# A change to a kernel

A Trainium2 kernel in raw Bass. Each change is traced through the code before it is run; then its result is given, and at the end why.

## The inputs

From the reference program:

~~~python
D_MODEL = 1024
BATCH = 1
SEQ = 512
DEPTH = 1
D_MIX = D_MODEL
D_S5 = D_MIX // 2
S5_GROUP = 16
N_S5_GROUPS = D_S5 // S5_GROUP
S5_STATE = 64
D_GDN = D_MIX - D_S5
GDN_HEAD_DIM = 128
N_GDN_HEADS = D_GDN // GDN_HEAD_DIM
CONV_WIDTH = 4
CHUNK = 64
D_IN = D_S5 + 4 * D_GDN + 2 * N_GDN_HEADS
N_EXPERT_GROUPS = 4
EXPERTS_PER_GROUP = 8
N_EXPERTS = N_EXPERT_GROUPS * EXPERTS_PER_GROUP
TOP_K_IN_GROUP = 2
D_EXPERT = D_MODEL // 4
N_MOD = 6
EPS = 1e-6
POOL_WIDTH = D_MODEL // 2
POOL_GROUPS = 4
POOL_GROUP_DIM = POOL_WIDTH // POOL_GROUPS
POOL_WINDOWS = (2, 4, 8, 16)
LRU_WIDTH = D_MODEL
LRU_HEADS = 16
LRU_HEAD_DIM = LRU_WIDTH // LRU_HEADS
RG_C = 8.0
IN_COLS = POOL_WIDTH + 2 * LRU_WIDTH + 2 * D_MODEL
N_GROUPS = 4
EXP_PER_GROUP = 4
N_EXP = N_GROUPS * EXP_PER_GROUP
TOP_K = 2
D_EXPERT_2 = D_MODEL // 2
_drawn_inputs = setup_inputs
def setup_inputs(seed=0):
    out = dict(first_inputs(seed))
    for name, value in second_inputs(seed + 1).items():
        if name != "x":
            out[name + "_2"] = value
    return out
def setup_inputs(seed=0):
    import zlib
    import numpy as np
    out = dict(_drawn_inputs(seed))
    spreads = {}
    factors = {'norm1_g': 4.548,
     'norm2_g': 3.514,
     'lam_re': 200.0,
     'lam_im': 3.611,
     'log_step': 3.437,
     's5_b_re': 6.56,
     's5_b_im': 21.31,
     's5_c_re': 4.607,
     's5_c_im': 21.588,
     'w_glu': 4.769,
     'b_glu': 55.818,
     'gdn_norm_g': 5.109,
     'norm1_g_2': 3.65,
     'pool_scale_2': 4.949,
     'conv_b_2': 2.999,
     'rg_b_r_2': 32.185,
     'rg_b_i_2': 8.0,
     'norm2_g_2': 2.743,
     'router_group_b_2': 5.149,
     'router_expert_b_2': 24.968,
     'norm_f_g_2': 22.9}
    for name, (base, spread) in spreads.items():
        noise = np.random.default_rng([zlib.crc32(name.encode()), seed]).standard_normal(out[name].shape)
        drawn = base * np.exp(spread * noise) if base else spread * noise
        out[name] = jnp.asarray(drawn.astype(out[name].dtype))
    for name, factor in factors.items():
        out[name] = (out[name] * factor).astype(out[name].dtype)
    return out
~~~

## The kernel

This version passes the check below. Parts that the changes do not touch are left out, as marked.

~~~python
from contextlib import ExitStack
import concourse.bass as bass
from concourse import mybir
F32 = mybir.dt.float32
I32 = mybir.dt.int32
U32 = mybir.dt.uint32
ALU = mybir.AluOpType
ACT = mybir.ActivationFunctionType
AX = mybir.AxisListType
P = 128
T = 512
NT = T // P
D = 1024
KD = D // P
HALF = 512
# ... lines 16 to 18 left out
CH = 64
NH = 4
G16 = 16
NS5 = 16
# ... lines 23 to 51 left out
class Experts:
    def __init__(self, tag, NE, NG, EG, HV, F, runs, slots, early, later, router, bias, gu, dn, gate, x_rows, y_rows,
# ... lines 54 to 61 left out
        tiles = [x for x, k in runs for _ in range(k)]
        self.base = [P // 4 * tiles.index(x) for x in range(NE)]
        self.cap = [P // 4 * tiles.count(x) for x in range(NE)]
        assert self.cap[F:] == sorted(self.cap[F:], reverse=True)
        self.wide = [sum(1 for c in self.cap[F:] if c >= 32 * k) for k in (2, 3, 4)]
        self.NP = (len(tiles) + 3) // 4
        rows = [tiles[4 * i:4 * i + 4] for i in range(self.NP)]
        self.units = [(x, v) for row in rows for x in dict.fromkeys(row) if x < F for v in range(HV)][0:NU]
        self.steps, self.last, self.ups, self.downs = [], [], [], []
        count = 0
        for row in rows:
# ... lines 73 to 75 left out
        self.last = [0] * len(self.units)
        for row in rows:
# ... lines 78 to 182 left out
def token_mixer(nc, m, d, s5, g):
    with ExitStack() as ctx:
# ... lines 185 to 188 left out
        to_row, back, states, y_ps = ps[:, 4:8, :], ps[:, 4, :], ps[:, 5:7, :], ps[:, 7, :]
# ... lines 190 to 198 left out
        free, state = s5.c_pow[:].rearrange("p i r c -> p (i r c)"), s5.x[:]
# ... lines 200 to 212 left out
        both = m.qkv[:, 0:8, :].rearrange("p k n -> p (k n)").rearrange("p (h t n) -> p h t n", h=NH, t=NT)
# ... lines 214 to 231 left out
        cmr, cx, w_ev, upd, done, zs = (sem(n) for n in ("cmr", "cx", "wev", "upd", "done", "zs"))
        vk, vk_ev, xs, vals, val_ev = (sem(n) for n in ("vk", "vkev", "xs", "vals", "valev"))
        vp, vn_r, so, s_r, oo, o_ev, o_sq, o_q = (sem(n) for n in ("vp", "vnr", "so", "sr", "oo", "oev", "osq", "oq"))
        orec, oroot, o_n, o_tr, fin = (sem(n) for n in ("orec", "oroot", "on", "otr", "fin"))
        b_rows, g_cols = m.big[0:NADA, 0:HALF], m.big[0:KD, 1536:1664]
        part = m.big[:, 2560:3584].rearrange("p (r n) -> p r n", r=2)
        fold = m.big[:, 3840:3968]
        bin_t = m.big[:, 3968:6016].rearrange("p (i r c) -> p i r c", i=NS5, r=2)
        eye2, by_row = m.big[:, 6016:6080], m.big[:, 6080:6096].rearrange("p (q r) -> p q r", r=4)
        shift, scale = m.big[:, 6096:6104], m.big[:, 6104:6112]
        squares_of_x = m.big[:, 7168:8192]
        x_n = m.big[:, 12288:14336].rearrange("p (r n) -> p r n", r=2)
        b_rep = m.spare.rearrange("p (i r c) -> p i r c", i=NS5, r=2)
        g_row, scale2 = m.mods[:, 2 * D:3 * D], m.mods[:, 4 * D:5 * D]
        late_rows = [m.mods[:, 4096:4608], m.mods[:, 3072:3584]]
        late_mods = [m.mods[:, 4096:6144], m.mods[:, 2048:4096]]
        late_bank = [ps[:, 7, :], ps[:, 6, :]]
        c_bc = m.mods[:, 3584:3840].rearrange("p (k n) -> p k n", k=KD)
        sc = m.mods[:, 4608:4928].rearrange("p (n i) -> p n i", n=20)
        c_act, skip = m.mods[:, 4928:4936], m.mods[:, 4936:4952]
        sel = m.mods[:, 4952:4960].rearrange("p (a b) -> p a b", a=2)
        ms, rstd = m.mods[:, 4960:4964], m.mods[:, 4964:4968]
        (STEP, XR, RHO1, TH, K, R, HS, SN, BRE, BIM, DEN, CR, CI, RHO, TURN, T3, T0, T1, T2, T4) = \
            (sc[:, n, :] for n in range(20))
        x_ps, tp = ps[:, 4:6, :], ps[:, 6:8, :]
        par, const, c_done, cb_done, fold_ready = sem("par"), sem("const"), sem("cact"), sem("cbc"), sem("fold")
        ev, pool_own, rows_ready, c_in = sem("ev"), sem("pool"), sem("rowsin"), sem("cin")
        lam_a, lam_v = sem("lama"), sem("lamv")
        folded, squared, inverse, rooted, scaled, columns, scale_in, turned, a_out, a_done = \
            (sem(f"n1_{n}") for n in ("folded", "sq", "inv", "root", "scaled", "cols", "scale", "tr", "out", "done"))
        skip_in, skip_ps, skip_out, bin_in, bin_turned, bin_out, taps_in, taps_ps, taps_r, perm_own, padded = \
            (sem(n) for n in ("skipin", "skip", "skipout", "bin", "bturn", "bout", "tin", "tps", "tapsr", "perm", "pad"))
        bias_in, g_in, mod_st, mods_in = m.late_sems
        mod_ev, scale2_r, rows_st, shift_in, gate_in = (sem(n) for n in ("modev", "scale2", "rowsst", "shin", "gatein"))
        of_pair = lambda ap: ap.rearrange("p (n h) -> p n h", h=G16)
        by_lag = lambda ap, lags: ap.rearrange("p i (k h) -> p i k h", k=lags)
        def product_of(eng, n):
            if n % 4 == 3:
                m.stream.wait_used(eng, IN0 + n // 4)
            else:
                eng.wait_ge(mm, n // 4 * 3 + n % 4 + 1)
        half_t = [slice(0, HALF // 2), slice(HALF // 2, HALF)]
        quarter = lambda ap: ap.rearrange("p (k n) -> p k n", k=4)
        first_slot, second_slot = (m.ring[:, (IN0 + n) % RING, :] for n in (1, 2))
        b_of = quarters(m.a_t)
        t1, t2, t4, s1 = (quarter(first_slot[:, n * D:(n + 1) * D]) for n in range(4))
        s2, s4 = (quarter(second_slot[:, n * D:(n + 1) * D]) for n in range(2))
        t3 = b_of[0, 1]
        v_rows = second_slot[:, 2 * D:4 * D].rearrange("p (n t) -> p n t", n=4)
        rows_at = {3: (v_rows[:, 0:2, :], v_rows[:, 2:4, :]), 4: (m.z_t[:, 0:2, :], m.z_t[:, 2:4, :])}
        both_p = lambda bank: ps[:, bank, :].rearrange("p (b t) -> p b t", b=2)
        def block_of(q, a, b):
            w = m.ring[:, (IN0 + q) % RING, :].rearrange("p (k n) -> p k n", k=KD)
            return w[:, 4 * b:4 * b + 4, 2 * a * P:2 * (a + 1) * P]
        def multiplied(eng, q, what):
            if what == "p4":
                m.stream.wait_used(eng, IN0 + q)
            else:
                eng.wait_ge(mm, 9 + 6 * (q - 3) + ("p1", "p2", "p5", "p6", "p3", "p7").index(what) + 1)
        def added_up(eng, q, what):
            eng.wait_ge(x_out, 8 + 7 * (q - 3) + ("c11", "u2", "u4", "c12", "u3", "c22", "c21").index(what) + 1)
        def moved_out(eng, q, what):
            eng.wait_ge(rows, 4 + ((3, "p1"), (4, "p1"), (4, "p5")).index((q, what)) + 1)
        def summed(eng, q, what):
            names = [(3, n) for n in ("t1", "s1", "t2", "s2", "s4", "t4", "s3", "t3")] + [(4, n) for n in ("s1", "s2", "s4", "s3")]
            eng.wait_ge(perm_own, 16 + names.index((q, what)) + 1)
        with nc.Block() as block:
            @block.sync
            def _(sp):
                sp.dma_start(m.par[:, 0:KD], d["cols"][:, 0:KD]).then_inc(c_in, 16)
                sp.dma_start(m.par[:, KD:], d["cols"][:, KD:]).then_inc(par, 16)
                sp.dma_start(m.x[:], d["x"]).then_inc(m.x_in, 16)
                m.stream.load(sp, ADA0, IN0 + RING)
                sp.wait_ge(m.x_in, 16)
                for k in range(2):
                    sp.dma_start(d["y_rows"][k * T:(k + 1) * T].rearrange("(t p) n -> p t n", p=P), m.x[:]).then_inc(finite, 16)
                m.stream.load(sp, IN0 + RING, LATE[0])
                m.stream.load(sp, LATE[2], LATE[2] + 1)
                multiplied(sp, 4, "p3")
                sp.wait_ge(conv, 12)
                m.stream.load(sp, LATE[1], LATE[1] + 1)
                m.stream.wait_used(sp, IN0 + 4)
                sp.wait_ge(done, 16)
                m.stream.load(sp, LATE[0], LATE[0] + 1)
                m.stream.load(sp, LATE[3], LATE[7])
                m.stream.load(sp, OUT0, OUT0 + 2)
                m.stream.load(sp, LATE[7], LATE[7] + 1)
                sp.wait_ge(mod_ev, 2)
                for c in (2, 3, 0, 1):
                    sp.dma_start(d["mod_rows"][1:2, c * HALF:(c + 1) * HALF], late_rows[1][32 * c:32 * c + 1, :]).then_inc(rows_st, 16)
                sp.wait_ge(rows_st, 64)
                sp.wait_ge(scale2_r, 2)
                sp.dma_start(m.mods[:, 3 * D:4 * D], d["mod_rows"][1, D:2 * D].partition_broadcast(P)).then_inc(shift_in, 16)
                sp.dma_start(m.mods[:, 2 * D:3 * D], d["mod_rows"][1, 0:D].partition_broadcast(P)).then_inc(gate_in, 16)
                sp.wait_ge(finite, 32)
                sp.wait_ge(shift_in, 16)
                sp.wait_ge(gate_in, 16)
            @block.gpsimd
            def _(pool):
                st = Steps(pool, pool_own)
                pool.memset(m.ones[:], 1.0).then_inc(const, 1)
                st.link(pool.memset(m.strip[:], 0.0))
                st.link(pool.memset(m.strip[:, 31:32], 1.0))
                st.link(pool.memset(m.ident[:], 0.0))
                pool.affine_select(out=m.ident[:], in_=m.ident[:], compare_op=ALU.not_equal, fill=1.0, base=0,
                                   pattern=[[-1, P]], channel_multiplier=1).then_inc(const, 1)
                st.link(pool.memset(fold, 0.0))
                for g in range(4):
                    pool.memset(fold[32 * g:32 * g + 1, :], 1.0).then_inc(fold_ready, 1)
                    pool.wait_ge(fold_ready, g + 1)
                pool.iota(m.t_row[:], [[1, T]], base=0, channel_multiplier=0,
                          allow_small_or_imprecise_dtypes=True).then_inc(const, 1)
                st.link(pool.memset(m.tri[:], 1.0))
                st.link(pool.affine_select(out=m.tri[:], in_=m.tri[:], compare_op=ALU.is_gt, fill=0.0, base=0,
                                           pattern=[[1, P]], channel_multiplier=-1))
                st.link(pool.memset(m.upto[:], 1.0))
                st.link(pool.affine_select(out=m.upto[:], in_=m.upto[:], compare_op=ALU.is_ge, fill=0.0, base=0,
# ... lines 349 to 422 left out
            def _(dve):
                st = Steps(dve, own)
                tt, ts, stt = dve.tensor_tensor, dve.tensor_scalar, dve.scalar_tensor_tensor
                taps = at(m.par, "conv_w")
                a, b, c, e = (buf[:, n, :] for n in range(4))
                pairs = lambda ap: ap.rearrange("p (i n) -> p i n", i=4)
                def scan(q):
                    four = slice(4 * q, 4 * q + 4)
                    cs, sn = s5.cos[:, four, :], s5.sin[:, four, :]
                    s_re, s_im = pairs(states[:, 0, :]), pairs(states[:, 1, :])
# ... lines 433 to 456 left out
                def convolve(n):
                    o, z = tap_sum(n), ps[:, n % 4, :] if n < 8 else v_rows[:, n - 8, :]
                    w = lambda k: taps[:, 4 * n + k:4 * n + k + 1]
                    dve.wait_ge(term, n + 1)
                    st.link(stt(o[:, 1:], z[:, :T - 1], w(2), o[:, 1:], ALU.mult, ALU.add))
                    st.link(stt(o[:, 2:], z[:, :T - 2], w(1), o[:, 2:], ALU.mult, ALU.add))
                    stt(o[:, 3:], z[:, :T - 3], w(0), o[:, 3:], ALU.mult, ALU.add).then_inc(conv, 1)
# ... lines 464 to 524 left out
                bb = [bin_t[:, :, r, 48:64] for r in range(2)]
                tb = s5.x[:, 0, 0:256].rearrange("p (n h) -> p n h", h=G16)
                for r, (x, y, op) in enumerate(((br, bi, ALU.subtract), (bi, br, ALU.add))):
                    st.link(tt(bb[r], x, over(CR, G16), ALU.mult))
                    st.link(tt(tb, y, over(CI, G16), ALU.mult))
                    st.link(tt(bb[r], bb[r], tb, op))
                def times_power(to, re, im, k, minus):
                    st.link(tt(to(0), re, over(pr(k), G16), ALU.mult))
                    st.link(tt(tb, im, over(pi(k), G16), ALU.mult))
                    st.link(tt(to(0), to(0), tb, ALU.subtract))
                    st.link(tt(to(1), re, over(pi(k), G16), ALU.mult))
                    st.link(tt(tb, im, over(pr(k), G16), ALU.mult))
# ... lines 537 to 539 left out
                for k in (3, 2, 1):
                    end = times_power(lambda r: bin_t[:, :, r, G16 * (3 - k):G16 * (4 - k)], bb[0], bb[1], k, False)
# ... lines 542 to 546 left out
                dve.tensor_copy(skip[:], tp[:, 0, 0:NS5]).then_inc(skip_out, 1)
                for r in range(2):
                    st.link(dve.tensor_copy(by_lag(b_rep[:, :, r, :], 4), bb[r].unsqueeze(2).to_broadcast([P, NS5, 4, G16])))
# ... lines 550 to 562 left out
                c_lag = lambda k: (lambda r: s5.c_pow[:, :, r, G16 * k:G16 * (k + 1)])
                st.link(ts(s5.c_pow[:, :, 0, 0:G16], cr, 1.0, None, ALU.mult))
                st.link(ts(s5.c_pow[:, :, 1, 0:G16], ci, -1.0, None, ALU.mult))
# ... lines 566 to 576 left out
                st.link(tt(s5.cos, rows_of(m.t_row[:, 0:P], NS5), over(s5.turn4[:], P), ALU.mult))
# ... lines 578 to 587 left out
                st.link(tt(s5.taps, over(skip[:], CH), rows_of(eye2, NS5), ALU.mult))
                dve.wait_ge(taps_ps, 2)
                lags = tp[:, 0:2, :].rearrange("p b (i c) -> p (b i) c", c=CH)
                for j in range(4):
                    o = s5.taps[:, :, G16 * j:CH]
                    end = stt(o, lags[:, :, 0:CH - G16 * j], sel[:, 0, j:j + 1], o, ALU.mult, ALU.add)
# ... lines 594 to 677 left out
                def update(i):
# ... lines 679 to 681 left out
                    if lv < 5:
                        both = xx[:, t].rearrange("p x h n -> p (x h n)")
                        tt(both, both, b, ALU.subtract).then_inc(done, 1)
                    else:
                        tt(xx[:, t, 1], xx[:, t, 1], h4(b[:, 256:512]), ALU.subtract).then_inc(done, 1)
                        dve.wait_ge(done, i + 1)
# ... lines 688 to 711 left out
                def scan_out(q):
                    dve.wait_ge(sig, q + 1)
                    tt(m.y_t[:, q, :].rearrange("p (n j) -> p n j", j=4), by_time(m.u_t[:, q, :]), by_time(buf[:, q, :]), ALU.mult)\
# ... lines 715 to 775 left out
                for c in range(8):
# ... lines 777 to 781 left out
                    if c == 0:
# ... lines 783 to 785 left out
                        dve.tensor_copy(state[:, 1, :], ps[:, 1, :]).then_inc(s_r, 1)
# ... lines 787 to 790 left out
                    if 0 < c < 7:
                        dve.wait_ge(s_r, c)
                        st.link(tt(h4(state[:, (c + 1) % 2, :]), h4(state[:, c % 2, :]), over(g.gl[:, a, 4 * t:4 * t + 4], P), ALU.mult))
# ... lines 794 to 797 left out
                        tt(state[:, (c + 1) % 2, :], state[:, (c + 1) % 2, :], ps[:, 1, :], ALU.add).then_inc(s_r, 1)
# ... lines 799 to 825 left out
            def _(act):
                def channels_out(q):
                    product_of(act, q)
                    act.activation(m.u_t[:, q, :].rearrange("p (j n) -> p j n", j=4),
                                   ps[:, q, :].rearrange("p (n j) -> p j n", j=4), ACT.Copy).then_inc(copied, 1)
                def rows_out(q):
                    act.wait_ge(to_rows, 4)
                    act.activation(m.u_t[:, q, :].rearrange("p (i n) -> p i n", i=4), to_row[:, :, q * P:(q + 1) * P], ACT.Copy)\
# ... lines 834 to 847 left out
                def gelu(q):
                    act.wait_ge(y_mm, q + 1)
                    act.activation(m.u_t[:, q, :], y_ps, ACT.Gelu_apprx_tanh).then_inc(gel, 1)
                def back_out(q):
                    act.wait_ge(to_ch, q + 1)
                    act.activation(m.u_t[:, q, :], back, ACT.Copy).then_inc(ch, 1)
# ... lines 854 to 893 left out
                def bin_copy(b):
                    act.wait_ge(bin_turned, b + 1)
                    act.activation(s5.b_in[:, 4 * b:4 * b + 4, :, :].rearrange("p i r s -> p (i r s)"), tp[:, b % 2, :], ACT.Copy)\
# ... lines 897 to 1058 left out
            def _(pe):
# ... lines 1060 to 1108 left out
                    if q == 3:
                        bank_free(11)
                    else:
                        added_up(pe, 3, "c21")
                    summed(pe, q, "s2")
                    block_product(3, s2, t2).then_inc(mm, 1)
                def p3(q):
                    moved_out(pe, q, "p1")
                    summed(pe, q, "s4")
                    block_product(0, s4, b_of[1, 1]).then_inc(mm, 1)
                def p7(q):
                    added_up(pe, q, "c11")
                    summed(pe, q, "s3")
                    summed(pe, 3, "t3")
                    block_product(1, block_of(q, 1, 0), t3).then_inc(mm, 1)
                def p4(q):
                    added_up(pe, q, "u2" if q == 3 else "c12")
                    m.stream.free(block_product(3 if q == 3 else 0, block_of(q, 1, 1), t4), IN0 + q)
                def turn_rows(q):
                    pe.wait_ge(copied, q + 1)
                    if q == 0:
                        pe.wait_ge(taps_r, 1)
                        pe.wait_ge(gd, 3)
                    for j in range(4):
                        for r in range(4):
                            s = slice(32 * r, 32 * r + 32)
                            last = pe.matmul(to_row[:, r, q * P:(q + 1) * P], s5.perm[s, j, :], m.u_t[s, q, j * P:(j + 1) * P],
                                             start=(j == 0), stop=(j == 3))
                    last.then_inc(to_rows, 1)
                def inputs(q):
                    pe.wait_ge(rows, 4)
                    if q:
                        pe.wait_ge(rotated, q)
                    for i in range(4):
                        n = slice(i * P, (i + 1) * P)
                        for r in range(2):
                            for g in range(2):
                                s = slice(CH * g, CH * g + CH)
                                last = pe.matmul(states[s, r, n], s5.b_in[s, 4 * q + i, r, :], m.u_t[s, q, n], start=True, stop=True)
                    last.then_inc(bu, 1)
                def outputs(q):
                    pe.wait_ge(x_out, 2 * q + 2)
                    if q:
                        pe.wait_ge(gel, q)
                    for i in range(4):
                        n = slice(i * P, (i + 1) * P)
                        for g in range(2):
                            s = slice(CH * g, CH * g + CH)
                            pe.matmul(y_ps[s, n], s5.taps[s, 4 * q + i, :], m.u_t[s, q, n], start=True, stop=False)
                        for r in range(2):
                            for g in range(2):
                                s = slice(CH * g, CH * g + CH)
                                last = pe.matmul(y_ps[s, n], s5.c_pow[s, 4 * q + i, r, G16:5 * G16], s5.x[s, r, n],
                                                 start=False, stop=(r == 1))
                    last.then_inc(y_mm, 1)
                def turn_back(q):
                    pe.wait_ge(gel, q + 1)
                    if q:
                        pe.wait_ge(ch, q)
                    for j in range(4):
                        for i in range(4):
                            last = pe.matmul(back[32 * i:32 * i + 32, j * P:(j + 1) * P], s5.of_time[:, j, :], m.u_t[:, q, i * P:(i + 1) * P],
                                             start=True, stop=True)
                    last.then_inc(to_ch, 1)
                def chunk_ends():
                    pe.wait_ge(gv, 2)
                    pe.matmul(ps[:, 5, 64:80], m.upto[:], G, start=True, stop=True)
                    pe.matmul(ps[:, 5, 80:96], m.same[:], G, start=True, stop=True)
                    for a in range(2):
                        last = pe.matmul(ps[:, 5, 96 + 16 * a:112 + 16 * a], m.same[:, CH * a:CH * a + 1].to_broadcast([P, P]), G,
                                         start=True, stop=True)
                    last.then_inc(gc, 1)
                def add_squares(n):
                    o = slice(32 * (n % 4), 32 * (n % 4) + 32)
                    pe.wait_ge(sqd, n + 1)
                    if n < 4:
                        pe.wait_ge(ch, 4)
                    pe.matmul(ps[o, 4, :], m.strip[:, 31 - n // 4:63 - n // 4], sq[:, n % 4, :], start=(n < 4), stop=(n >= 4))\
                      .then_inc(ssum, 1)
                def spread(n):
                    o, c = slice(32 * (n % 4), 32 * (n % 4) + 32), 32 * (n % 4) + n // 4
                    pe.wait_ge(root, 1)
                    if n >= 4:
                        pe.wait_ge(normed, 4)
                    pe.matmul(ps[:, 4 + n % 4, :], m.ident[o, c:c + 1].to_broadcast([32, P]), length[o, :], start=True, stop=True)\
                      .then_inc(lens, 1)
                def score(t):
                    ba, bb, bc = (4, 5, 6) if t % 2 == 0 else (7, 2, 3)
# ... lines 1197 to 1226 left out
                def first(i):
# ... lines 1228 to 1234 left out
                    if lv > 1:
                        pe.wait_ge(done, i - 3)
# ... lines 1237 to 1241 left out
                def second(i):
                    lv, t = steps[i]
                    pe.wait_ge(w_ev, i + 1)
                    if i >= 3:
                        pe.wait_ge(done, i - 2)
# ... lines 1247 to 1264 left out
                def values(t):
# ... lines 1266 to 1269 left out
                    elif t == 1:
                        pe.wait_ge(done, 20)
# ... lines 1272 to 1283 left out
                def glu(lo, hi):
                    w = m.ring[:, GLU0 % RING, 0:2048].rearrange("p (k n) -> p k n", k=4)
                    for n in range(lo, hi):
# ... lines 1287 to 1292 left out
                        last = pe.matmul(ps[:, 4 + q % 2, :], w[:, k, q * P:(q + 1) * P], m.u_t[:, k, :], start=(k == 0), stop=(k == 3))
# ... lines 1294 to 1297 left out
                def recall(c):
# ... lines 1299 to 1303 left out
                    for h in range(NH):
                        n = slice(h * P, (h + 1) * P)
                        last = pe.matmul(ps[:, 2 + c % 2, n], both[:, h, t, P * a:P * a + P], state[:, c % 2, n], start=True, stop=True)
# ... lines 1307 to 1332 left out
                        last = pe.transpose(ps[:, 7, n], o_tok[:, t % 2, n], m.ident[:])
                    last.then_inc(o_tr, 1)
                def mixed(q, lo, hi):
                    if lo == 4:
                        m.stream.wait(pe, OUT0 + q)
                        pe.wait_ge(o_q, 6 + q)
                        pe.wait_ge(fin, 2)
                    w = m.ring[:, (OUT0 + q) % RING, :].rearrange("p (k n) -> p k n", k=KD)
                    for k in range(lo, hi):
                        if k < 4:
                            pe.wait_ge(yout, k + 1)
                        pe.matmul(ps[:, 2 + q, :], m.y_t[:, k, 0:P], w[:, k, :], start=(k == 4), stop=(k == 3))
                def columns_of(n):
                    pe.wait_ge(ev, n + 1)
                    for j in range(4):
                        last = pe.matmul(ps[:, 3, 4 * n + j:4 * n + j + 1], part[:, n % 2, j * P:(j + 1) * P], fold[:, 0:1],
                                         start=True, stop=True)
                    last.then_inc(folded, 1)
                    if n == 3:
                        pe.matmul(ps[:, 3, 16:24], g_cols, m.ident[0:KD, 0:KD], start=True, stop=True).then_inc(columns, 1)
                def skip_rows():
                    pe.wait_ge(perm_own, 16)
                    pe.wait_ge(skip_in, 1)
                    for j in range(4):
                        last = pe.matmul(tp[:, 0, 0:NS5], s5.perm[:, j, :], m.big[:, 6080:6096], start=(j == 0), stop=(j == 3))
                    last.then_inc(skip_ps, 1)
                def turn_bin(b):
                    pe.wait_ge(bin_in, 1)
                    pe.wait_ge(skip_out, 1)
                    if b >= 2:
                        pe.wait_ge(bin_out, b - 1)
                    for i in range(4 * b, 4 * b + 4):
                        for r in range(2):
                            for g in range(2):
                                s, o = slice(CH * g, CH * g + CH), CH * (2 * (i % 4) + r)
                                last = pe.matmul(tp[s, b % 2, o:o + CH], bin_t[s, i, r, :], m.ident[s, s], start=True, stop=True)
                    last.then_inc(bin_turned, 1)
                def taps_of(b):
                    pe.wait_ge(taps_in, 1)
                    pe.wait_ge(bin_out, b + 3)
                    for i in range(8 * b, 8 * b + 8):
                        for r in range(2):
                            for g in range(2):
                                s, o = slice(CH * g, CH * g + CH), CH * (i % 8)
                                last = pe.matmul(tp[s, b, o:o + CH], b_rep[s, i, r, :], s5.c_pow[s, i, r, 0:CH], start=(r == 0), stop=(r == 1))
                    last.then_inc(taps_ps, 1)
                def turn(t):
                    pe.wait_ge(scaled, t + 1)
                    for h in range(2):
                        if t:
                            pe.wait_ge(a_out, 2 * t - 1 + h)
                        for k in range(4):
                            c = 4 * h + k
                            last = pe.transpose(x_ps[:, h, k * P:(k + 1) * P], x_n[:, t % 2, c * P:(c + 1) * P], m.ident[:])
                        last.then_inc(turned, 1)
                def modulation(n):
                    m.stream.wait(pe, ADA0 + n)
                    if n >= 2:
                        pe.wait_ge(ev, n - 1)
                    w = m.ring[:, n % RING, :].rearrange("p (k n) -> p k n", k=KD)
                    for k in range(KD):
                        g = slice(32 * (k % 4), 32 * (k % 4) + 32)
                        last = pe.matmul(ps[g, n % 2, :], c_bc[:, k, :], w[:, k, :], start=(k < 4), stop=False)
                    for a4 in range(4):
                        g, cols = slice(32 * a4, 32 * a4 + 32), slice(a4 * P, (a4 + 1) * P)
                        last = pe.matmul(ps[g, n % 2, cols], m.ident[0:NADA, n:n + 1].to_broadcast([NADA, 32]), b_rows[:, cols],
                                         start=False, stop=True)
                    m.stream.free(last, ADA0 + n)
                def late_part(i):
                    h, j = i // 4, i % 4
                    m.stream.wait(pe, LATE[i])
                    if i == 0:
                        pe.wait_ge(vk_ev, 24)
                    if i == 4:
                        pe.wait_ge(val_ev, 8)
                    w = m.ring[:, LATE[i] % RING, :].rearrange("p (c k n) -> p c k n", c=4, k=2)
                    for k in range(2):
                        for c in range(4):
                            o = slice(32 * c, 32 * c + 32)
# ... lines 1412 to 1585 left out
def mix_and_route(nc, m, c, chunk0, gate, scale, shift, g_src, mixer, ctx, x):
# ... lines 1587 to 1614 left out
    slots, both, oh = sb("slots", [P, NT, NE]), sb("both", [P, NT, NE]), sb("oh", [P, NT, 2, NE])
# ... lines 1616 to 1622 left out
    gex, one, iot = c.gex, c.one, c.iot
# ... lines 1624 to 1669 left out
    def gpsimd(pool):
        if mixer is not None:
            merge.gpsimd(pool)
        for ap, pat, base, chan in ((iot[:], [[1, 32]], 0, 0), (iot_m[:], [[1, 32]], -64, 0),
                                    (row_of[:].rearrange("p (q a b) -> p q a b", q=4, a=8), [[32, 4], [1, 8], [8, 4]], 0, 0),
                                    (ids[:], [[P, NT], [T, 2]], -8192, 1), (e_col[:], [[0, 1]], 0, 1),
# ... lines 1676 to 1839 left out
    def vector(dve):
# ... lines 1841 to 1985 left out
        for b in range(2):
            s, two = slice(NT * b, NT * b + NT), slice(2 * b, 2 * b + 2)
            st.link(tt(roh[:, s, :], rows_of(row_of[:], NT), over(flat(lo2[:, two, :]), P), ALU.is_equal))
            st.link(tt(joh[:, s, :], rows_of(iot[:, 0:NS], NT), over(flat(job2[:, two, :]), NS), ALU.is_equal))
            tt(joh[:, s, :], joh[:, s, :], over(flat(ids[:, two, :]), NS), ALU.mult).then_inc(hot, 1)
# ... lines 1991 to 1994 left out
    def token_lists(dve):
# ... lines 1996 to 1998 left out
        st.link(ts(dest[:, 0, :], pt, T - 0.5 - 8192.0, -float(T), ALU.is_gt, ALU.mult))
# ... lines 2000 to 2007 left out
def gather(pool, m, c, i):
    to = m.y_t[:].rearrange("p k n -> p (k n)").rearrange("p (b n) -> p b n", b=4)[:, i % 2, :]
    pool.indirect_dma_start(to, None, c.x_rows, bass.IndirectOffsetOnAxis(c.token[:, i:i + 1], 0), bounds_check=T - 1,
                            oob_is_err=False).then_inc(c.got[i % 2], 16)
def experts(nc, m, c, tail_of, ctx, x):
# ... lines 2013 to 2071 left out
    def gpsimd(pool):
        def scatter(i):
            pool.wait_ge(ya, i + 1)
            pool.wait_ge(yd, i + 1)
            pool.indirect_dma_start(c.y_rows, bass.IndirectOffsetOnAxis(c.dest[:, i:i + 1], 0),
                                    out_at(i), None, bounds_check=2 * T - 1, oob_is_err=False)\
# ... lines 2078 to 2264 left out
def overflow(nc, m, c, x, ctx):
# ... lines 2266 to 2279 left out
    def tiles(eng, body, before, behind=None):
# ... lines 2281 to 2288 left out
    def sync(sp):
# ... lines 2290 to 2312 left out
        tiles(sp, body, before, behind)
    def gpsimd(pool):
# ... lines 2315 to 2321 left out
        def body(i):
# ... lines 2323 to 2325 left out
            pool.indirect_dma_start(xg, None, c.x_rows, bass.IndirectOffsetOnAxis(idx[:], 0),
                                    bounds_check=T - 1, oob_is_err=False).then_inc(got, 16)
# ... lines 2328 to 2331 left out
            pool.indirect_dma_start(c.y_rows, bass.IndirectOffsetOnAxis(to[:], 0), ysb, None,
                                    bounds_check=2 * T - 1, oob_is_err=False).then_inc(stored, 16)
            pool.wait_ge(stored, i * 16 + 16)
        tiles(pool, body, before)
        pool.memset(to[:], 0).then_inc(x.complete, 1)
    def tensor(pe):
# ... lines 2338 to 2367 left out
        tiles(pe, body, before)
    def scalar(act):
# ... lines 2370 to 2389 left out
        tiles(act, body, before)
    def vector(dve):
# ... lines 2392 to 2412 left out
        tiles(dve, body, before, behind)
# ... lines 2414 to 2422 left out
    row = m.x[:, t, :]
# ... lines 2424 to 2446 left out
    row = m.x[:, t, q * HALF:(q + 1) * HALF]
# ... lines 2448 to 2455 left out
def combine_and_store(nc, m, c, x, ctx, d):
# ... lines 2457 to 2462 left out
    g_in, done, own, sq, inv, root, scaled, fin_a, fin_v, stored, most, last = \
        (sem(n) for n in ("g", "done", "own", "sq", "inv", "root", "z", "fina", "finv", "stored", "most", "last"))
# ... lines 2465 to 2481 left out
    def scalar(act):
        for t in range(NT):
            for q in range(2):
                act.wait_ge(done, 2 * t + q + 1)
# ... lines 2486 to 2499 left out
    def vector(dve):
        st = chain
        stt, ts, tt = dve.scalar_tensor_tensor, dve.tensor_scalar, dve.tensor_tensor
        def scale(t, q):
            if t == 0:
                dve.wait_ge(g_in, 16)
            dve.wait_ge(done, 2 * t + q + 1)
# ... lines 2507 to 2518 left out
        for t in range(NT):
            for q in range(2):
                add_half(dve, m, x, t, q, last, most, done)
# ... lines 2522 to 2530 left out
def second_mixer(m, d):
    s = Shared()
    tiles = lambda lo, n: m.big[:, lo:lo + n * T].rearrange("p (n t) -> p n t", n=n)
    s.lru, s.gate, s.pool, s.pool_y = tiles(0, 8), tiles(4096, 8), tiles(8192, 4), tiles(10240, 4)
    s.heads = m.big[:, 12288:13312].rearrange("p (a b c) -> p a b c", a=2, b=8)
    s.pool_w = m.big[:, 13312:13824].rearrange("p (a b) -> p a b", a=4)
    s.merge_gate = [s.gate[:, q, :] for q in range(8)] + [m.mods[:, q * T:(q + 1) * T] for q in range(6)]
    s.merge_gate += [m.big[:, 12288 + q * T:12288 + (q + 1) * T] for q in range(2)]
# ... lines 2539 to 2548 left out
def combine_and_project(nc, m, c, x, ctx, d, s):
# ... lines 2550 to 2564 left out
    part = lambda n: m.mods[:, n * T:(n + 1) * T]
    xc = m.mods[:, 0:2 * T].rearrange("p (b t) -> p b t", b=2)
    r, i_, mu, inv_ = (part(n) for n in range(2, 6))
    w2, w3 = (m.big[:, 12288 + n * T:12288 + (n + 1) * T] for n in range(2))
# ... lines 2569 to 2572 left out
    taps = at(m.par, "conv_w2")
# ... lines 2574 to 2602 left out
    two = lambda ap: [quarter(ap[:, 0:HALF]), quarter(ap[:, HALF:D])]
    heads_at = m.big[:, 12288:13312]
    late_mods = [two(m.mods[:, n * D:(n + 1) * D]) for n in (3, 4, 5)]
    pooled_at = [[quarter(s.pool_y[:, n + p, :]) for p in range(2)] for n in (0, 2)]
    s_at = {1: late_mods, 2: [two(par_at)] + pooled_at, 3: late_mods, 4: [two(par_at)] + pooled_at, 5: late_mods,
            6: [two(m.mods[:, n * D:(n + 1) * D]) for n in range(3)],
            7: [two(par_at), two(heads_at), two(m.mods[:, 3 * D:4 * D])],
            8: [two(m.mods[:, 4 * D:5 * D]), two(m.mods[:, 5 * D:6 * D]), [quarter(s.pool[:, n, :]) for n in (0, 1)]]}
    both_p = lambda bank: pz[:, bank, :].rearrange("p (b t) -> p b t", b=2)
    side_by_side = m.big[:, 0:8192].rearrange("p (g n t) -> p g n t", g=2, n=8)
    gate_rows = [s.gate[:, 2 * n:2 * n + 2, :] for n in range(4)] + \
                [m.mods[:, 2 * n * T:(2 * n + 2) * T].rearrange("p (b t) -> p b t", b=2) for n in range(3)] + \
# ... lines 2615 to 2848 left out
    def gpsimd(pool):
# ... lines 2850 to 2876 left out
        def average(g):
# ... lines 2878 to 2881 left out
            for k in range(g + 1):
                h = 1 << k
                st.link(pool.tensor_copy(dst[:, 0:h], src[:, 0:h]))
                st.link(pool.tensor_tensor(dst[:, h:], src[:, h:], src[:, :T - h], ALU.add))
# ... lines 2886 to 2916 left out
    def vector(dve):
# ... lines 2918 to 2979 left out
        def taps_of(n, late):
            o, q = xc[:, n % 2, :], s.lru[:, n, :]
            w = lambda k: taps[:, 4 * n + k:4 * n + k + 1]
            if late:
                st.link(stt(o[:, 2:], q[:, :T - 2], w(1), o[:, 2:], ALU.mult, ALU.add))
                stt(o[:, 3:], q[:, :T - 3], w(0), o[:, 3:], ALU.mult, ALU.add).then_inc(conv, 1)
            else:
                st.link(ts(o, q, w(3), at(m.par, "conv_b2")[:, n:n + 1], ALU.mult, ALU.add))
                st.link(stt(o[:, 1:], q[:, :T - 1], w(2), o[:, 1:], ALU.mult, ALU.add))
# ... lines 2989 to 3048 left out
class Merge:
    def __init__(self, m, c, s, sem, ps, a0, a1):
        self.m, self.s, self.ps = m, s, ps
        self.mm, self.added, self.moved, self.weights, self.done, self.own = \
            (sem(f"mg{n}") for n in ("mm", "add", "out", "sum", "done", "own"))
# ... lines 3054 to 3068 left out
        self.sums = {("a", u): [pairs(a0), pairs(a1)] for u in range(2)}
# ... lines 3070 to 3091 left out
    def rows_done(self, eng, t, k):
        eng.wait_ge(self.done, 3 * (k // 4) + 1 + (k % 4) // 2 * (1 + t // 2))
# ... lines 3094 to 3126 left out
        last = self.part(pe, w, u, 3, self.block(w, u, 1, 1), t[4])
# ... lines 3128 to 3140 left out
    def scalar(self, act):
        for w, u in self.moves:
            self.multiplied(act, w, u, "p1")
            if (w, u) == ("a", 1):
                act.wait_ge(self.done, 3)
# ... lines 3146 to 3164 left out
    def vector(self, dve):
# ... lines 3166 to 3176 left out
        def gated(w, u, r, n):
            rows = self.sums[w, u][r][:, :, n]
            st.link(tt(rows, rows, self.gates[w][2 * u + r][:, :, n], ALU.mult))
            if w == "b":
                tt(rows, rows, self.sums["a", u][r][:, :, n], ALU.add).then_inc(self.done, 1)
# ... lines 3182 to 3228 left out
        c.gex, c.one, c.iot = keep("gex", [P, NT, c.NG]), keep("one", [P, 10, NT]), keep("iot", [P, 32])
# ... lines 3230 to 3260 left out
def program(nc, d):
    with ExitStack() as ctx:
# ... lines 3263 to 3265 left out
        d["x_rows"] = nc.dram_tensor("x_rows", (T, D), F32, kind="Internal").ap()
        d["x_rows2"] = nc.dram_tensor("x_rows2", (T, D), F32, kind="Internal").ap()
        d["y_rows"] = nc.dram_tensor("y_rows", (2 * T, D), F32, kind="Internal").ap()
# ... lines 3269 to 3278 left out
        m.ident, m.ones, m.tri = sb("ident", [P, P]), sb("ones", [P, P]), sb("tri", [P, P])
        masks = sb("masks", [P, D])
        m.upto, m.same = masks[:, 0:P], masks[:, P:2 * P]
        m.level = masks[:, 2 * P:8 * P].rearrange("p (n k) -> p n k", n=6)
        m.gate2 = masks[:]
        m.t_row = sb("t_row", [P, T])
# ... lines 3285 to 3322 left out
        m.y_t = m.a_t = sb("y_t", [P, KD, T])
        with ExitStack() as mixer:
            keep = lambda name, shape: mixer.enter_context(nc.sbuf_tensor(name, shape, F32))
            m.gates, m.strip = keep("gates", [P, NT * 8]), keep("strip", [P, 64])
            tiles = lambda lo, n: m.big[:, lo:lo + n * T].rearrange("p (n t) -> p n t", n=n)
            m.u_t, m.qkv, m.z_t = tiles(0, 4), tiles(2048, 12), tiles(8192, 4)
            with ExitStack() as scan:
                keep = lambda name, shape: scan.enter_context(nc.sbuf_tensor(name, shape, F32))
                s5 = Shared()
                s5.c_pow, s5.x = keep("s5_c_pow", [P, NS5, 2, 5 * G16]), keep("s5_x", [P, 2, T])
                s5.power, s5.rho4 = keep("s5_power", [P, 2, 4, NS5]), keep("s5_rho4", [P, NS5])
                s5.turn4, s5.half_pi = keep("s5_turn4", [P, NS5]), keep("s5_half_pi", [P, 1])
                s5.of_time, s5.fold8 = keep("s5_of_time", [P, 4, 32])[:], keep("s5_fold8", [P, 8])
                s5.w_pad = s5.x[:, 1, 0:256].rearrange("p (k n) -> p k n", k=KD)
                s5.perm = m.big[:, 6656:7168].rearrange("p (j c) -> p j c", j=4)
                s5.taps = m.big[:, 7168:8192].rearrange("p (i c) -> p i c", i=NS5)
                s5.b_in = m.big[:, 8192:10240].rearrange("p (i r s) -> p i r s", i=NS5, r=2)
                s5.cos = m.big[:, 10240:12288].rearrange("p (i n) -> p i n", i=NS5)
                s5.sin = m.big[:, 12288:14336].rearrange("p (i n) -> p i n", i=NS5)
                g = Shared()
                g.col, g.gl = keep("dr_col", [P, 11, NT * NH]), keep("dr_gl", [P, 2, NT * NH])
                m.both_stages = ExitStack()
                m.mix_ps = m.both_stages.enter_context(nc.psum_tensor("mix_ps", [P, 8, HALF], F32))
                token_mixer(nc, m, d, s5, g)
        clear_semaphores(nc, m.phase_sems)
        s = second_mixer(m, d)
        moe(nc, m, m1, OUT0, mod(2), mod(4), mod(3), None, None, lambda *a: combine_and_project(*a, d, s))
        clear_semaphores(nc, m.expert_sems)
        moe(nc, m, m2, OUT20, None, None, None, d["norm2_g2"], s, lambda *a: combine_and_store(*a, d))
_OUT = (1, T, D)
def _layouts(i):
    import numpy as np
    f = lambda a: np.ascontiguousarray(a)
    col = lambda a, n: a.reshape(n, P).T
    chunks = lambda w, k, n: f(w.reshape(k, P, -1, n).transpose(2, 1, 0, 3).reshape(-1, P, k * n))
    state = lambda a: a.reshape(NS5, P).T
    tiles = lambda a, k: a.reshape(k, P, -1).transpose(1, 0, 2).reshape(P, -1)
    taps = lambda w, n: w.T.reshape(n, P, 4).transpose(1, 0, 2).reshape(P, -1)
    bt = lambda b: b.reshape(NS5, P, G16).transpose(1, 0, 2).reshape(P, -1)
    ct = lambda c: c.transpose(0, 2, 1).reshape(NS5, P, G16).transpose(1, 0, 2).reshape(P, -1)
    w_in = i["w_in"][0]
    w2 = i["w_in_2"][0]
    turns = [w2[:, o + n * P:o + (n + 1) * P] for n in range(8) for o in (512, 1536)]
    w_in2 = np.concatenate(turns + [w2[:, 0:512], w2[:, 2560:]], 1)
    cols = dict(
        c=col(i["c"][0], 8), s5_d=col(i["s5_d"][0], 4), b_glu=col(i["b_glu"][0], 4), conv_w=taps(i["conv_w"][0], 12),
        gdn_g=i["gdn_norm_g"][0].reshape(P, 1), lam_re=state(i["lam_re"][0]), lam_im=state(i["lam_im"][0]),
        log_step=state(np.repeat(i["log_step"][0], 64)), b_re=bt(i["s5_b_re"][0]), b_im=bt(i["s5_b_im"][0]),
        c_re=ct(i["s5_c_re"][0]), c_im=ct(i["s5_c_im"][0]), w_gates=tiles(w_in[:, 2560:], KD),
        w_router=tiles(np.concatenate([i["w_router_grp"][0], i["w_router_exp"][0]], 1), KD),
        pool_scale=col(i["pool_scale_2"][0], 4), conv_w2=taps(i["conv_w_2"][0], 8), conv_b2=col(i["conv_b_2"][0], 8),
        b_r=col(i["rg_b_r_2"][0], 8), b_i=col(i["rg_b_i_2"][0], 8), lam2=col(i["rg_lambda_2"][0], 8),
        w_router2=tiles(np.concatenate([i["router_group_w_2"][0], i["router_expert_w_2"][0]], 1), KD))
    gu = lambda g, u, e: f(np.concatenate([g.reshape(-1, KD, P, 1, e).transpose(0, 2, 1, 3, 4),
                                           u.reshape(-1, KD, P, 1, e).transpose(0, 2, 1, 3, 4)], 3).reshape(-1, P, KD * 2 * e))
    half = lambda w: w.reshape(16, D, 2, 256).transpose(0, 2, 1, 3).reshape(32, D, 256)
    dn = lambda w: f(w.reshape(32, 2, P, D).transpose(0, 2, 1, 3).reshape(32, P, 2 * D))
    heads = lambda w: w.reshape(8, P, 64).transpose(1, 0, 2).reshape(P, -1)
    return dict(
        x=f(i["x"][0].reshape(NT, P, D).transpose(1, 0, 2)),
        cols=f(np.concatenate([cols[n].reshape(P, k) for n, k in COLS], 1)),
        rows=f(np.concatenate([i["a_log"][0], i["dt_bias"][0], i["router_group_b_2"][0], i["router_expert_b_2"][0]])),
        b_ada=f(i["b_ada"]), norm1_g=f(i["norm1_g"][0]), norm2_g=f(i["norm2_g"][0]), normf_g=f(i["normf_g"]),
        norm1_g2=f(i["norm1_g_2"][0]), norm2_g2=f(i["norm2_g_2"][0]), normf_g2=f(i["norm_f_g_2"]),
        w_ada=chunks(i["w_ada"][0], KD, HALF), w_in=chunks(w_in[:, :2560], KD, HALF),
        w_glu=chunks(i["w_glu"][0], 4, HALF)[0], w_out=chunks(i["w_out"][0], KD, HALF),
        gu=gu(i["w_gate"][0], i["w_up"][0], 256), dn=dn(i["w_down"][0]),
        w_in2=chunks(w_in2, KD, HALF), proj_a=chunks(i["proj_a_2"][0], 4, D)[0],
        proj_b=chunks(i["proj_b_2"][0], KD, HALF), w_out2=chunks(i["w_out_2"][0], KD, HALF),
        heads=f(np.concatenate([heads(i["rg_w_r_2"][0]), heads(i["rg_w_i_2"][0])], 1)),
        pool_w=f(i["pool_w_2"][0].transpose(1, 0, 2).reshape(P, -1)),
        gu2=gu(half(i["exp_w_gate_2"][0]), half(i["exp_w_up_2"][0]), 256), dn2=dn(i["exp_w_down_2"][0]))
def kernel(**inputs):
    import numpy as np
# ... lines 3397 to 3401 left out
    d["out"] = nc.dram_tensor("out", (T, D), F32, kind="ExternalOutput").ap()
    program(nc, d)
    r = run_bass_kernel_spmd(nc, [{f"in_{k}": v for k, v in arrays.items()}], core_ids=[0])
    return r.results[0]["out"].reshape(_OUT)
~~~

## The check

Each version is built for the chip and then run in the instruction-level simulator with its race detector on. The run must end, and the outputs must be finite and agree with the reference within bounds. A version can fail by a data race, a semaphore race, a deadlock, NaN or inf, wrong values, a read of memory that it has not written, or a refusal by the build. The simulator fills memory that was never written with NaN and refuses most reads of bytes that still belong to an earlier tile.

## Change 1, to the kernel above

~~~diff
--- before.py
+++ after.py
@@ -264,6 +264,8 @@
         bias_in, g_in, mod_st, mods_in = m.late_sems
         mod_ev, scale2_r, rows_st, shift_in, gate_in = (sem(n) for n in ("modev", "scale2", "rowsst", "shin", "gatein"))
         of_pair = lambda ap: ap.rearrange("p (n h) -> p n h", h=G16)
+        channels_at = lambda g: slice(CH * g, CH * g + CH)
+        states_at = lambda i, g: slice(CH * (g ^ (i % 2)), CH * (g ^ (i % 2)) + CH)
         by_lag = lambda ap, lags: ap.rearrange("p i (k h) -> p i k h", k=lags)
         def product_of(eng, n):
             if n % 4 == 3:
@@ -1139,27 +1141,32 @@
                     pe.wait_ge(rows, 4)
                     if q:
                         pe.wait_ge(rotated, q)
-                    for i in range(4):
-                        n = slice(i * P, (i + 1) * P)
+                    for two in (0, 2):
                         for r in range(2):
-                            for g in range(2):
-                                s = slice(CH * g, CH * g + CH)
-                                last = pe.matmul(states[s, r, n], s5.b_in[s, 4 * q + i, r, :], m.u_t[s, q, n], start=True, stop=True)
+                            for i in (two, two + 1):
+                                n = slice(i * P, (i + 1) * P)
+                                for g in range(2):
+                                    s = channels_at(g)
+                                    last = pe.matmul(states[states_at(i, g), r, n], s5.b_in[s, 4 * q + i, r, :], m.u_t[s, q, n],
+                                                     start=True, stop=True)
                     last.then_inc(bu, 1)
                 def outputs(q):
                     pe.wait_ge(x_out, 2 * q + 2)
                     if q:
                         pe.wait_ge(gel, q)
-                    for i in range(4):
-                        n = slice(i * P, (i + 1) * P)
-                        for g in range(2):
-                            s = slice(CH * g, CH * g + CH)
-                            pe.matmul(y_ps[s, n], s5.taps[s, 4 * q + i, :], m.u_t[s, q, n], start=True, stop=False)
+                    for two in (0, 2):
+                        for i in (two + 1, two):
+                            n = slice(i * P, (i + 1) * P)
+                            for g in range(2):
+                                s = channels_at(g)
+                                pe.matmul(y_ps[s, n], s5.taps[s, 4 * q + i, :], m.u_t[s, q, n], start=True, stop=False)
                         for r in range(2):
-                            for g in range(2):
-                                s = slice(CH * g, CH * g + CH)
-                                last = pe.matmul(y_ps[s, n], s5.c_pow[s, 4 * q + i, r, G16:5 * G16], s5.x[s, r, n],
-                                                 start=False, stop=(r == 1))
+                            for i in (two, two + 1):
+                                n = slice(i * P, (i + 1) * P)
+                                for g in range(2):
+                                    s = states_at(i, g)
+                                    last = pe.matmul(y_ps[channels_at(g), n], s5.c_pow[s, 4 * q + i, r, G16:5 * G16], s5.x[s, r, n],
+                                                     start=False, stop=(r == 1))
                     last.then_inc(y_mm, 1)
                 def turn_back(q):
                     pe.wait_ge(gel, q + 1)
@@ -1364,8 +1371,8 @@
                     for i in range(4 * b, 4 * b + 4):
                         for r in range(2):
                             for g in range(2):
-                                s, o = slice(CH * g, CH * g + CH), CH * (2 * (i % 4) + r)
-                                last = pe.matmul(tp[s, b % 2, o:o + CH], bin_t[s, i, r, :], m.ident[s, s], start=True, stop=True)
+                                s, o = states_at(i, g), CH * (2 * (i % 4) + r)
+                                last = pe.matmul(tp[channels_at(g), b % 2, o:o + CH], bin_t[s, i, r, :], m.ident[s, s], start=True, stop=True)
                     last.then_inc(bin_turned, 1)
                 def taps_of(b):
                     pe.wait_ge(taps_in, 1)
@@ -1373,8 +1380,9 @@
                     for i in range(8 * b, 8 * b + 8):
                         for r in range(2):
                             for g in range(2):
-                                s, o = slice(CH * g, CH * g + CH), CH * (i % 8)
-                                last = pe.matmul(tp[s, b, o:o + CH], b_rep[s, i, r, :], s5.c_pow[s, i, r, 0:CH], start=(r == 0), stop=(r == 1))
+                                s, o = states_at(i, g), CH * (i % 8)
+                                last = pe.matmul(tp[channels_at(g), b, o:o + CH], b_rep[s, i, r, :], s5.c_pow[s, i, r, 0:CH],
+                                                 start=(r == 0), stop=(r == 1))
                     last.then_inc(taps_ps, 1)
                 def turn(t):
                     pe.wait_ge(scaled, t + 1)
@@ -3355,11 +3363,15 @@
     f = lambda a: np.ascontiguousarray(a)
     col = lambda a, n: a.reshape(n, P).T
     chunks = lambda w, k, n: f(w.reshape(k, P, -1, n).transpose(2, 1, 0, 3).reshape(-1, P, k * n))
-    state = lambda a: a.reshape(NS5, P).T
+    def paired(a):
+        tiles = a.reshape(NS5, 2, CH, -1).copy()
+        tiles[1::2] = tiles[1::2, ::-1]
+        return tiles.reshape(NS5, P, -1)
+    state = lambda a: paired(a)[:, :, 0].T
     tiles = lambda a, k: a.reshape(k, P, -1).transpose(1, 0, 2).reshape(P, -1)
     taps = lambda w, n: w.T.reshape(n, P, 4).transpose(1, 0, 2).reshape(P, -1)
-    bt = lambda b: b.reshape(NS5, P, G16).transpose(1, 0, 2).reshape(P, -1)
-    ct = lambda c: c.transpose(0, 2, 1).reshape(NS5, P, G16).transpose(1, 0, 2).reshape(P, -1)
+    bt = lambda b: paired(b).transpose(1, 0, 2).reshape(P, -1)
+    ct = lambda c: paired(c.transpose(0, 2, 1)).transpose(1, 0, 2).reshape(P, -1)
     w_in = i["w_in"][0]
     w2 = i["w_in_2"][0]
     turns = [w2[:, o + n * P:o + (n + 1) * P] for n in range(8) for o in (512, 1536)]
~~~

### Trace

**1. The hunks in order.**
- Hunk 1 adds two slice helpers. `channels_at(g)` is 0:64 or 64:128. `states_at(i, g)` is the same for even i and swapped for odd i.
- Hunk 2 alters `inputs(q)`: `states` (banks 5 and 6) is written at `states_at(i, g)`, and the loops become pair, r, i, g. In `outputs(q)`, on `y_ps` (bank 7), the taps products of a pair now come first, in the order `(two + 1, two)`. The `s5.c_pow` products of both tiles follow.
- Hunk 3 alters `turn_bin(b)`: it reads `bin_t` at `states_at` and writes `tp[channels_at(g), b % 2, ...]` (banks 6, 7).
- Hunk 4 alters `taps_of(b)`: it reads `b_rep` and `s5.c_pow` at `states_at` and writes `tp[channels_at(g), b, ...]`.
- Hunk 5 alters the host layouts: `paired` swaps the halves of odd tiles for `state`, `bt` and `ct`.
- No semaphore, wait or increment changes.

**2. Host layout.** Is every per-state array swapped alike? `paired` reshapes to (16, 2, 64, -1) and reverses axis 1 on tiles 1, 3, ..., 15. For `lam_re`, 2048 values become (16, 2, 64, 1), then (16, 128, 1); `[:, :, 0].T` gives (128, 16), the old shape. `log_step` is repeated 64 times, hence also 2048 values. `bt` yields (16, 128, 16), transposed and flattened to (128, 256) as before, and `ct` does the same after its transpose. `.copy()` keeps the assignment off the input. So lam, step, B and C agree on where a state sits. The printed vector code on these arrays is elementwise per partition. Parts of the power and rotation code are left out.

**3. `turn_bin`, by hand.** b=0, i=0: g=0 reads `bin_t[0:64]` with `ident[0:64, 0:64]` and writes partitions 0:64; g=1 works on 64:128. For i=1, g=0 reads rows 64:128, where `paired` put the states of channel half 0, and writes partitions 0:64. The result is B transposed, with channels on partitions and states along columns. For i=15 (b=3), o = 64·(2·3+r), at most 448, so it ends at 512, one bank. `bin_copy` copies whole banks unchanged. Both operands start at the same partition, 0 or 64, a legal row tile.

**4. `taps_of`, by hand.** i=1, g=0: r=0 with start, then r=1 without, both from rows 64:128 into `tp[0:64, 0, 64:128]`. Between the two comes g=1, r=0, which starts a group in partitions 64:128, other quadrants. The next start in quadrants 0 and 1 is for i=2, after group i=1 is complete. The groups do not disturb each other, and i=8..15 in bank 7 behave likewise.

**5. `inputs`, by hand.** q=0, two=0, r=0: i=0 writes `states[0:64, 0, 0:128]` from rows 0:64 and `states[64:128, 0, 0:128]` from rows 64:128. i=1 writes `states[64:128, 0, 128:256]` from rows 0:64 and `states[0:64, 0, 128:256]` from rows 64:128. The last trip is two=2, r=1, i=3, g=1. Each is a lone start/stop product, so clearing bits loses nothing. Every one of the 1024 columns is written on all 128 partitions before `last.then_inc(bu, 1)`. The swapped placement matches the swapped `lam` that the scan uses.

**6. Row tiles meeting in a bank.** Can i=0, g=1 (rows 64, partitions 64) and i=1, g=0 (rows 0, partitions 64) be in flight together? Both write bank 5, quadrants 2 and 3. The Trainium skill's PSUM page says that two TensorE writes from different row tiles into one bank and quadrant raise a collision when concurrent, and that software must order them. Nothing on the page orders them: both sit on `pe` without a wait between. The old code kept row tile g in column tile g, so it never had this pair. `turn_bin` and `taps_of` gain similar pairs on odd i, as does `outputs`. This is a real hazard of the chip. Whether the race detector models row tiles of the same engine does not appear from the code.

**7. `outputs`: does each group keep its partial sum?** The written bits decide. q=0, two=0; follow bank 7, partitions 0:64 (g=0), columns A = 0:128 (i=0) and B = 128:256 (i=1).
- Taps, i=1: `start=True, stop=False` clears the bits of bank 7 in quadrants 0 and 1, writes B and sets B's bits.
- Taps, i=0: `start=True` again, in the same bank and quadrants. The PSUM page states that a first matmul clears the bits of the whole 2 KiB bank over the quadrants it writes, and not just its own columns. B's bits are now clear, its data still there. A is written and A's bits are set.
- `c_pow`, r=0, i=0, `start=False`: A's bits are set, so it adds.
- `c_pow`, r=0, i=1, `start=False`: B's bits are clear, so it overwrites. The taps product in B is lost, and the bits become set.
- `c_pow`, r=1: both add.
A holds taps + re + im; B holds re + im only.

**8. Does the other half or another pair escape?** For g=1, partitions 64:128 undergo the same sequence in quadrants 2 and 3. For two=2, the starts of i=3 and then i=2 clear the bank again: columns 384:512 lose their taps product, columns 256:384 keep it. Columns 0:256 are complete by then and keep their data, since only bits are cleared. The q=3 trip is the same, so 8 of 16 tiles lose `s5.taps`. The old order finished i's r=1 product before the next i's start, so no open group was ever cut. No wait or zeroing between the two starts restores the bits, and the order is program order on `pe`, the same on every schedule.

**9. What is lost.** `s5.taps` starts from `tt(s5.taps, over(skip[:], CH), rows_of(eye2, NS5), ALU.mult)` and then adds the lag products. So the missing term is the skip term of `s5_d` and the in-block lags of the scan. The value, wrong in half of the S5 channels, goes through `ACT.Gelu_apprx_tanh` on `y_ps`, then `turn_back`, the GLU and `m.y_t`, into the output projection. It stays finite: B's columns are written, so no NaN arises. An error of this size in half the S5 channels, followed by expert routing, should exceed any ordinary bound.

**10. Weighing.** The data permutation is consistent and the operands are legal. Two faults remain. The row-tile sharing of a bank in steps 5 and 6 comes earlier in the run, but depends on overlap and on whether the detector treats two products of one engine as conflicting. The cut accumulation group in `outputs` is certain under the written-bit rule. The forecast is finite but wrong outputs, with a reported PSUM conflict as the main alternative.

Verdict before the run: it gives wrong values (chance of passing: 7 in 100).

### Result

The version failed with a data race.

~~~text
PsumBankConflict: PSUM bank conflict (core 0): PE WRITE(mix_ps) and the earlier PE WRITE(mix_ps) both use PSUM bank 6, partitions 0-31, and nothing orders them: the earlier instruction is PE instruction #113 and engine PE is only synchronized with PE instructions through #103. PSUM collision: two Tensor Engine matmuls from different row tiles (stationary operands at SBUF partitions 0 and 64, tiling mode 64x64) write the same PSUM bank quadrant (partitions 0-63 and 0-63) without ordering. The PE array runs different row tiles of one tiling mode concurrently; on trn2 this is NRT error 1004 (PSUM_COLLISION) at 4 or more fp32 columns per matmul and silently wrong sums at 1-2 columns.
Prior Instruction I-1728 :  PE Matmult out=[dt.float32@mix_ps_set+3136:[[4096, 64], [1, 64]]] in=[dt.float32@ident_set:[[128, 64], [1, 64]], dt.float32@store_set+20416:[[30720, 64], [1, 64]]] start_tensor_calc=True stop_tensor_calc=True tile_size=(64, 64) tile_position=(0, 0) 
Current Instruction I-1730 :  PE Matmult out=[dt.float32@mix_ps_set+3200:[[4096, 64], [1, 64]]] in=[dt.float32@ident_set+8256:[[128, 64], [1, 64]], dt.float32@store_set+1986560:[[30720, 64], [1, 64]]] start_tensor_calc=True stop_tensor_calc=True tile_size=(64, 64) tile_position=(64, 0) 
~~~

## Trying a fix

Step 6 found this fault, naming `turn_bin` among its places. PE instructions I-1728 and I-1730 are its i=0, g=0, r=1 and i=1, g=0, r=0 products: row tiles 0 and 64, both in `tp[0:64, 0]`, bank 6. The repair here is to order them in all four functions, and also to cure step 7's cut groups.

~~~diff
--- before.py
+++ after.py
@@ -265,4 +265,5 @@
         mod_ev, scale2_r, rows_st, shift_in, gate_in = (sem(n) for n in ("modev", "scale2", "rowsst", "shin", "gatein"))
         of_pair = lambda ap: ap.rearrange("p (n h) -> p n h", h=G16)
+        tiles_apart = sem("tilesapart")
         channels_at = lambda g: slice(CH * g, CH * g + CH)
         states_at = lambda i, g: slice(CH * (g ^ (i % 2)), CH * (g ^ (i % 2)) + CH)
@@ -1138,34 +1139,45 @@
                                              start=(j == 0), stop=(j == 3))
                     last.then_inc(to_rows, 1)
+                apart = [0]
+                def settle(product):
+                    apart[0] += 1
+                    product.then_inc(tiles_apart, 1)
+                    pe.wait_ge(tiles_apart, apart[0])
                 def inputs(q):
                     pe.wait_ge(rows, 4)
                     if q:
                         pe.wait_ge(rotated, q)
-                    for two in (0, 2):
-                        for r in range(2):
-                            for i in (two, two + 1):
-                                n = slice(i * P, (i + 1) * P)
-                                for g in range(2):
-                                    s = channels_at(g)
-                                    last = pe.matmul(states[states_at(i, g), r, n], s5.b_in[s, 4 * q + i, r, :], m.u_t[s, q, n],
-                                                     start=True, stop=True)
+                    for phase in range(2):
+                        for i in range(4):
+                            n, r = slice(i * P, (i + 1) * P), (i + phase) % 2
+                            for g in range(2):
+                                s = channels_at(g)
+                                last = pe.matmul(states[states_at(i, g), r, n], s5.b_in[s, 4 * q + i, r, :], m.u_t[s, q, n],
+                                                 start=True, stop=True)
+                        if phase == 0:
+                            settle(last)
                     last.then_inc(bu, 1)
+                def from_states(q, i):
+                    n = slice(i * P, (i + 1) * P)
+                    for r in range(2):
+                        for g in range(2):
+                            s = states_at(i, g)
+                            last = pe.matmul(y_ps[channels_at(g), n], s5.c_pow[s, 4 * q + i, r, G16:5 * G16], s5.x[s, r, n],
+                                             start=False, stop=(r == 1))
+                    return last
                 def outputs(q):
                     pe.wait_ge(x_out, 2 * q + 2)
                     if q:
                         pe.wait_ge(gel, q)
-                    for two in (0, 2):
-                        for i in (two + 1, two):
-                            n = slice(i * P, (i + 1) * P)
-                            for g in range(2):
-                                s = channels_at(g)
-                                pe.matmul(y_ps[s, n], s5.taps[s, 4 * q + i, :], m.u_t[s, q, n], start=True, stop=False)
-                        for r in range(2):
-                            for i in (two, two + 1):
-                                n = slice(i * P, (i + 1) * P)
-                                for g in range(2):
-                                    s = states_at(i, g)
-                                    last = pe.matmul(y_ps[channels_at(g), n], s5.c_pow[s, 4 * q + i, r, G16:5 * G16], s5.x[s, r, n],
-                                                     start=False, stop=(r == 1))
+                    for i in (0, 2, 1, 3):
+                        n = slice(i * P, (i + 1) * P)
+                        for g in range(2):
+                            s = channels_at(g)
+                            last = pe.matmul(y_ps[s, n], s5.taps[s, 4 * q + i, :], m.u_t[s, q, n], start=(i < 3), stop=False)
+                        if i % 2 == 0:
+                            last = from_states(q, i)
+                    settle(last)
+                    for i in (1, 3):
+                        last = from_states(q, i)
                     last.then_inc(y_mm, 1)
                 def turn_back(q):
@@ -1369,19 +1381,25 @@
                     if b >= 2:
                         pe.wait_ge(bin_out, b - 1)
-                    for i in range(4 * b, 4 * b + 4):
-                        for r in range(2):
-                            for g in range(2):
-                                s, o = states_at(i, g), CH * (2 * (i % 4) + r)
-                                last = pe.matmul(tp[channels_at(g), b % 2, o:o + CH], bin_t[s, i, r, :], m.ident[s, s], start=True, stop=True)
+                    for odd in range(2):
+                        for i in range(4 * b + odd, 4 * b + 4, 2):
+                            for r in range(2):
+                                for g in range(2):
+                                    s, o = states_at(i, g), CH * (2 * (i % 4) + r)
+                                    last = pe.matmul(tp[channels_at(g), b % 2, o:o + CH], bin_t[s, i, r, :], m.ident[s, s], start=True, stop=True)
+                        if odd == 0:
+                            settle(last)
                     last.then_inc(bin_turned, 1)
                 def taps_of(b):
                     pe.wait_ge(taps_in, 1)
                     pe.wait_ge(bin_out, b + 3)
-                    for i in range(8 * b, 8 * b + 8):
-                        for r in range(2):
-                            for g in range(2):
-                                s, o = states_at(i, g), CH * (i % 8)
-                                last = pe.matmul(tp[channels_at(g), b, o:o + CH], b_rep[s, i, r, :], s5.c_pow[s, i, r, 0:CH],
-                                                 start=(r == 0), stop=(r == 1))
+                    for odd in range(2):
+                        for i in range(8 * b + odd, 8 * b + 8, 2):
+                            for r in range(2):
+                                for g in range(2):
+                                    s, o = states_at(i, g), CH * (i % 8)
+                                    last = pe.matmul(tp[channels_at(g), b, o:o + CH], b_rep[s, i, r, :], s5.c_pow[s, i, r, 0:CH],
+                                                     start=(r == 0), stop=(r == 1))
+                        if odd == 0:
+                            settle(last)
                     last.then_inc(taps_ps, 1)
                 def turn(t):
~~~

A wait on the last even product orders each switch of row tiles. `inputs` still mixes all four array tiles, with even and odd tiles in different banks per phase. In `outputs`, even groups finish first; i=1 clears the bank, so i=3 without start overwrites and both partial sums survive. Existing reader waits order successive calls. The risks are one more semaphore, the simulator's view of an unstarted group, and left-out users of the permuted states. A pass is likely. Chance of passing: 82 in 100.

The patched version stopped with an error in the simulator.

~~~text
RuntimeError: I-2089: start=False matmul into mix_ps outside an open accumulation group in that PSUM bank (none started, already stopped, or the data belongs to another group): missing start=True?
~~~

### A second try, on top of the first

The row-tile conflict no longer shows; the run reaches a second fault, brought in by the first patch. The message names no function, but `start=(i < 3)` gives the i=3 `s5.taps` product in `outputs` `start=False`, and no product into its columns 384:512 opened a group before it; counted on from I-1728, I-2089 is not that one but the first i=3 `s5.c_pow` product (r=0, g=0), which also has `start=False`. The start of i=1 cleared the bits there and opened a group in that bank, and i=1's r=1 products had already stopped it when I-2089 came. Setting `start=True` on the i=3 `s5.taps` product would cut the open group of i=1, the fault of step 7. With i=1 first in the same bank and quadrants, a repair that gives i=3 a start of its own must therefore close i=1 before i=3 starts. Doing i=3 in reverse, states first with the start and taps last with the stop, achieves this with two row-tile switches instead of three.

~~~diff
--- before.py
+++ after.py
@@ -1164,5 +1164,5 @@
                             s = states_at(i, g)
                             last = pe.matmul(y_ps[channels_at(g), n], s5.c_pow[s, 4 * q + i, r, G16:5 * G16], s5.x[s, r, n],
-                                             start=False, stop=(r == 1))
+                                             start=(i == 3 and r == 0), stop=(i != 3 and r == 1))
                     return last
                 def outputs(q):
@@ -1170,15 +1170,17 @@
                     if q:
                         pe.wait_ge(gel, q)
-                    for i in (0, 2, 1, 3):
+                    def from_taps(i):
                         n = slice(i * P, (i + 1) * P)
                         for g in range(2):
                             s = channels_at(g)
-                            last = pe.matmul(y_ps[s, n], s5.taps[s, 4 * q + i, :], m.u_t[s, q, n], start=(i < 3), stop=False)
-                        if i % 2 == 0:
-                            last = from_states(q, i)
-                    settle(last)
-                    for i in (1, 3):
-                        last = from_states(q, i)
-                    last.then_inc(y_mm, 1)
+                            last = pe.matmul(y_ps[s, n], s5.taps[s, 4 * q + i, :], m.u_t[s, q, n], start=(i != 3), stop=(i == 3))
+                        return last
+                    for i in (0, 2):
+                        from_taps(i)
+                        from_states(q, i)
+                    settle(from_taps(1))
+                    from_states(q, 1)
+                    settle(from_states(q, 3))
+                    from_taps(3).then_inc(y_mm, 1)
                 def turn_back(q):
                     pe.wait_ge(gel, q + 1)
~~~

Every group now begins with a start, receives its remaining products and stops before the next start in its quadrants, so no partial sum is cut or left without a group. Both switches between row tiles in bank 7 have a wait. The final taps product carries `y_mm`, after everything else. The sum order of i=3 changes only rounding. Left-out users of the permuted state arrays remain the main risk, since no values have been compared yet. Chance of passing: 86 in 100.

The patched version passed the check.

The pass bears out the orderings and the closed groups; the version was not run on a chip. Waits now separate different row tiles that share a bank and quadrant. The first try's "A wait on the last even product" fits only `turn_bin` and `taps_of`: in `inputs` the wait is on the i=3 product that ends phase 0, and in `outputs` it was on the i=3 taps product; now the two waits there are on the i=1 taps product and the last i=3 state product. `inputs` still mixes four array tiles per phase; within one call, the other three functions no longer let products of the two placements overlap. The second try's new order for i=3 meets the simulator's rule on open groups: by the written bits the i=3 taps product had overwritten cleared columns, and the refused product would have added to it and kept the sum. The second cause's "no product into its columns 384:512 opened a group before it" holds only within `outputs`: `turn_rows(3)` opened and stopped groups there.

## Why change 1 failed

The deciding rule is in the message and the Trainium skill's PSUM page: different row tiles must not write one bank and quadrant concurrently, and software must order them. Disjoint columns do not help. Before the change the slice `s` served both operand rows and output partitions, so row tile g wrote only column tile g, in other quadrants. A chip would be harmed: the page reports measured collisions (error 1004 at four or more fp32 columns), and these products write 64.

The second fault has two rules. A start clears the written bits of its whole bank over the quadrants it writes, so two groups open there at once cannot both start. By the written bits alone, a product without a start could follow another group's clearing and overwrite. For the products of this kernel, the simulator refuses one without a start when no group is open in its bank and quadrants, as here after i=1's group had stopped. To satisfy both rules, a group here has to be closed before another product with a start goes to its bank and quadrants.

The trace in hindsight. Step 10 went wrong. It set the row-tile fault below the cut group because it "depends on overlap and on whether the detector treats two products of one engine as conflicting". The check counts unordered accesses, a PSUM bank conflict among them, so no actual overlap had to be shown. `turn_bin` runs in setup, before `outputs`, so its conflict is met first.

Step 3 tried i=0 and i=1 of that loop and closed on "a legal row tile". It listed rows 64:128 going to partitions 0:64 without comparing them with the preceding products in the same quadrants. Step 4 closed `taps_of` with "The groups do not disturb each other", which covers written bits only; i=0, g=0 and i=1, g=0 collide there too. Step 6 had the rule and named these places, but left it open.

The cut group of steps 7 and 8 follows from the PSUM page's clearing rule. No run tested that order: change 1 stopped before it, and the first try had already replaced it and was refused for a product outside an open group. The patched version closes each group in `outputs` before the next start and passes.

To carry over. When a change decouples operand rows from output partitions in row-tiled matmuls, list row tile, bank and output quadrant for neighbouring products. Two different row tiles of one tiling mode in one bank and quadrant need a wait or an explicit drain between them, even on one engine and at disjoint columns. Then check that no product with a start falls in the bank and quadrants of a group that is still to add, and, for this simulator, that each product without a start falls in an open group.
